# A change to a kernel

A Trainium2 kernel in Tile. Each change is traced through the code before it is run; then its result is given, and at the end why.

## The inputs

From the reference program:

~~~python
D_MODEL = 1024
BATCH = 1
SEQ = 512
DEPTH = 1
CHUNK = 64
N_META = 16
META_PAD = CHUNK - N_META
Q_BLOCK = 128
FOX_HEADS = 8
FOX_HEAD_DIM = 64
FOX_WIDTH = FOX_HEADS * FOX_HEAD_DIM
GDN_HEADS = 8
GDN_HEAD_DIM = 64
GDN_WIDTH = GDN_HEADS * GDN_HEAD_DIM
GDN_CONV = 4
D_FF = 2816
FFN_CONV = 3
IN_SPLITS = (3 * FOX_WIDTH, FOX_HEADS, 3 * GDN_WIDTH, GDN_WIDTH, GDN_HEADS, GDN_HEADS, 2 * D_MODEL)
IN_WIDTH = 3 * FOX_WIDTH + FOX_HEADS + 4 * GDN_WIDTH + 2 * GDN_HEADS + 2 * D_MODEL
RMS_EPS = 1e-6
NEG_INF = -1e30
kernel_name = "hybrid_fox_gdn_convffn_meta"
_first_inputs = setup_inputs
_narrow_inputs = setup_inputs
~~~

The reference program's inputs, by name, type and shape:

~~~text
x: float32 [1, 512, 1024]
meta_tokens: float32 [16, 1024]
w_in: float32 [1, 1024, 5656]
fgt_bias: float32 [1, 8]
gdn_conv_w: float32 [1, 4, 1536]
gdn_a_log: float32 [1, 8]
gdn_dt_bias: float32 [1, 8]
gdn_norm_w: float32 [1, 64]
gate_bias: float32 [1, 2048]
w_branch_fox: float32 [1, 512, 1024]
w_branch_gdn: float32 [1, 512, 1024]
w_out: float32 [1, 1024, 1024]
norm_mix_w: float32 [1, 1024]
norm_ffn_w: float32 [1, 1024]
ffn_w_up: float32 [1, 1024, 5632]
ffn_conv_w: float32 [1, 3, 5632]
ffn_conv_b: float32 [1, 5632]
ffn_w_down: float32 [1, 2816, 1024]
norm_final_w: float32 [1024]
~~~

## The kernel

This version passes the check below. Parts that the changes do not touch are left out, as marked.

~~~python
import math
from contextlib import ExitStack, nullcontext
import numpy as np
import concourse.bass as bass
import concourse.tile as tile
from concourse import mybir
from concourse._compat import with_exitstack
from concourse.bass_isa import ReduceOp
from concourse.masks import make_identity
F32 = mybir.dt.float32
F32R = mybir.dt.float32r
I32 = mybir.dt.int32
AF = mybir.ActivationFunctionType
ALU = mybir.AluOpType
AX = mybir.AxisListType
PSUM = bass.MemoryType.PSUM
DRAM = bass.MemoryType.DRAM
P = 128
D = 1024
KT = D // P
T = 528
NM = 16
OFF = 14
TO = T - OFF
SEQ = 512
DFF = 2816
FT = DFF // P
NCH = 9
C = 64
TP = NCH * C
EPS = 1e-6
GATES = list(range(8, 16)) + list(range(8))
TMPB = {'y': 2, 'cv': 2, 'th': 1, 'sq': 1}
SZB = 2
SOLVEP = 300
BF_A = 3
BFM = (0, 1, 3)
BPARTS = 1
INORDER = ()
W0K = 2
CC_AT = 1
N_WARM = 8
LAG = 0
X_AHEAD = 1
XPRIO = 1000
CSTQ = 1
MXC = 1
FQP = 200000
FXT = ("qf2", "kf2")
LATE = (1, 3, 2, 2)
BEHIND = 0
URGENT = 100000
FOXP = 100000
SOON_W = 200
SOON_E = 200
SOON_B = 100
F2B = 4
GRP = 4
N_EARLY = 11
N_FOX = 3
X_AT = 6
TAIL1 = [(2, 0, 6), (1, 0, 2)]
TAIL2 = [(1, 2, 6), (0, 0, 8)]
TAIL_N = 1
PLAN = "p0 m v0 p1 v1 v2 p2 p3 p4 p5 v3 p6 p7 p8 f t0 F F s0 f f f q0 f u0 k0 u1 w0 f s1 f f s2 s3 s4 s5 f a0 f f F F s6 a1 f s7 s8 f f"
NEG = -1e30
LN_EXP = "natural_log_exp_and_others"
PG_MIX, PG_FFN, PG_FIN, PG_GB, PG_SB, PG_AL, PG_NW = 0, 8, 16, 24, 40, 41, 49
PG_GC, PG_FC, PG_FB = 50, 98, 230
PG_N = 274
C_HM, C_PM, C_SG, C_SEL, C_M0, C_M1, C_HM2, C_R1, C_R2, C_AB = 0, 2, 6, 7, 39, 151, 279, 281, 409, 473
C_N = 601
AR = 104
T_X = 6 * 128
T_M = T_X + 5 * 2 * AR
@with_exitstack
def hybrid_block(ctx: ExitStack, tc: tile.TileContext, xT, w_in, w_bg, w_bf, w_out, w_up, w_down,
# ... lines 78 to 80 left out
    def note(name, ap):
        if dbg is not None:
            dbg(nc, name, ap)
    keep = ctx.enter_context(tc.tile_pool(name="keep", bufs=1))
    wraw = ctx.enter_context(tc.tile_pool(name="wraw", bufs=3))
    whi = ctx.enter_context(tc.tile_pool(name="whi", bufs=2))
    wlo = ctx.enter_context(tc.tile_pool(name="wlo", bufs=2))
    dram = ctx.enter_context(tc.tile_pool(name="dram", bufs=1, space=DRAM))
    mmp = ctx.enter_context(tc.tile_pool(name="mmp", bufs=3, space=PSUM))
    cst = keep.tile([P, C_N], F32, name="cst")
    prm = keep.tile([P, PG_N], F32, name="prm")
    ident = keep.tile([P, P], F32, name="ident")
    ones = keep.tile([P, P], F32, name="ones")
    epsb = keep.tile([P, 2], F32, name="epsb")
# ... lines 95 to 98 left out
    warm = mmp.tile([P, 512], F32, tag="mm", name="ps_warm")
    for i in range(N_WARM):
        pe.matmul(warm[:, 0:P], ident, ident, start=True, stop=True)
    def weights(src, k, name, eng=None, parts=1, cut=True):
        n = k * P
        raw = wraw.tile([P, 8 * P], F32, tag="raw", name=f"raw_{name}")
        hi = whi.tile([P, 8 * P], F32R, tag="hi", name=f"hi_{name}")
        lo = wlo.tile([P, 8 * P], F32R, tag="lo", name=f"lo_{name}")
        step = n // parts
        load = step if cut else n
        for a in range(0, n, load):
            nc.sync.dma_start(raw[:, a:a + load], src[:, a:a + load])
        with tc.high_priority(offset=SOON_W):
            for a in range(0, n, step):
                act.activation(hi[:, a:a + step], raw[:, a:a + step], AF.Copy)
                (eng or dve).tensor_tensor(lo[:, a:a + step], raw[:, a:a + step], hi[:, a:a + step].bitcast(F32), op=ALU.subtract)
        return hi, lo
    def product(ps, wh, wl, xh, xl, k0, k, a, b, first=True, last=True, w0=0):
        for i in range(k):
            ws = slice((w0 + i) * P, (w0 + i + 1) * P)
            pe.matmul(ps, wh[:, ws], xh[:, k0 + i, a:b], start=first and i == 0, stop=False)
            pe.matmul(ps, wh[:, ws], xl[:, k0 + i, a:b], start=False, stop=False)
            pe.matmul(ps, wl[:, ws], xh[:, k0 + i, a:b], start=False, stop=last and i == k - 1)
    def behind(eng):
        return tc.issue_after(next(i for i in reversed(nc.cur_bb.bb.instructions) if i.engine == eng.engine))
    def ln_exp_table():
        with behind(act):
            act.preload_act_table_set(LN_EXP)
    def norm_scale(pl, y, parts, n):
        v = pl.tile([P, n], F32, tag="nv", bufs=1, name="nv")
        t = pl.tile([P, n], F32, tag="nt", bufs=1, name="nt")
        for ps, a, b in parts:
            act.activation(y[:, a:b], ps, AF.Ln, scale=1.0 / D, bias=epsb[:, 0:1])
            dve.tensor_scalar(v[:, a:b], ps, 1.0 / D, EPS, op0=ALU.mult, op1=ALU.add)
        act.activation(y, y, AF.Exp, scale=-0.5)
        dve.tensor_tensor(t, y, y, op=ALU.mult)
        dve.scalar_tensor_tensor(t, t, -0.5, v, op0=ALU.mult, op1=ALU.mult)
        dve.scalar_tensor_tensor(y, t, 1.5, y, op0=ALU.add, op1=ALU.mult)
    ld = dram.tile([NCH, 4, P, C], F32, name="ld")
    xd = dram.tile([P, 32, 32], F32, name="xd")
    td = dram.tile([C, 32, 32], F32, name="td")
    x0d = dram.tile([8, 16, 16], F32, name="x0d")
    zd = dram.tile([4, P, TO], F32, name="zd")
    gd = dram.tile([16, P, TO], F32, name="gd")
    sd, rd = (dram.tile([4, 2, SEQ], F32, name=n) for n in ("sd", "rd"))
    qd = dram.tile([12, P, T], F32, name="qd")
    mix_ctx = ExitStack()
    mixp = mix_ctx.enter_context(tc.tile_pool(name="mixp", bufs=1, side="right"))
    gps_ctx = ExitStack()
    gps = gps_ctx.enter_context(tc.tile_pool(name="gps", bufs=1, space=PSUM))
    def bank(tag, name):
        return gps.tile([P, 512], F32, tag=tag, name=name, bufs=2 if tag == "a" else 3)
    ogT = mixp.tile([P, 4, TO], F32, name="ogT")
    proj_ctx = ExitStack()
    projp = proj_ctx.enter_context(tc.tile_pool(name="projp", bufs=1, side="right"))
    xh = projp.tile([P, KT, T], F32R, name="xh")
    xl = projp.tile([P, KT, T], F32R, name="xl")
    rstd = projp.tile([P, T], F32, name="rstd")
    rstdh = projp.tile([P, T], F32, name="rstdh")
    HALF = ((0, 264), (264, T))
    HALFO = ((OFF, OFF + 258), (OFF + 258, T))
    early = [(0, p) for p in range(4)] + [(1, g) for g in GATES[:N_EARLY]]
    early[X_AT:X_AT] = [(2, j) for j in range(3, 3 + N_FOX)]
    order, rest = list(range(9)), [(13, 17, 33)[kind] + i for kind, i in early]
    for step in PLAN.split():
        if step[0] in "fF":
            order += [rest.pop(0) for _ in range(int(step[1:] or 1))]
        elif step[0] in "vqkw":
            order.append({"v": 9, "q": 33, "k": 34, "w": 35}[step[0]] + int(step[1:]))
    assert not rest
    late_gates = [17 + g for g in GATES[N_EARLY:]]
    for p in range(4):
# ... lines 171 to 174 left out
    def w_in_tile(i):
        ready[i] = weights(w_in[i].rearrange("p k c -> p (k c)"), KT, f"in{i}", dve)
    def begin(i, halves, banks="mm"):
# ... lines 178 to 182 left out
        for h, (a, b) in enumerate(halves):
            tag = banks if isinstance(banks, str) else banks[h]
            ps = mmp.tile([P, 512], F32, tag="mm", name=f"ps_in{i}") if tag == "mm" else bank(tag, f"ps_in{i}")
# ... lines 186 to 191 left out
    def project(i, halves, evac):
        if i not in begun:
            begin(i, halves)
        with tc.high_priority(offset=SOON_E):
            for ps, a, b in begun.pop(i):
                evac(ps, a, b)
    with tc.tile_pool(name="inp", bufs=1) as inp:
        xr = inp.tile([P, KT, T], F32, name="xr")
        nc.scalar.dma_start(prm, par)
        w01, raw01 = [], []
        for i in range(2):
            raw01.append(wraw.tile([P, 8 * P], F32, tag="raw", name=f"raw_in{i}"))
            w01.append((inp.tile([P, 8 * P], F32R, name="hi_in0"), inp.tile([P, 8 * P], F32R, name="lo_in0")) if i == 0 else
                       (whi.tile([P, 8 * P], F32R, tag="hi", name="hi_in1"), wlo.tile([P, 8 * P], F32R, tag="lo", name="lo_in1")))
# ... lines 206 to 213 left out
        acc0 = inp.tile([P, T], F32, name="acc0")
        act.preload_act_table_set(LN_EXP)
        for k in range(KT):
# ... lines 217 to 228 left out
            sq = inp.tile([P, T], F32, tag="sq", bufs=3, name="sq") if k else acc0
# ... lines 230 to 232 left out
        for i, banks in enumerate((("mm", "mm"), ("mm", "b"))):
            begun[i] = [((mmp.tile([P, 512], F32, tag="mm", name=f"ps_in{i}") if t == "mm" else bank(t, f"ps_in{i}"))[:, :b - a], a, b)
# ... lines 235 to 253 left out
    fil = proj_ctx.enter_context(tc.tile_pool(name="fil", bufs=3, side="right"))
    gbh = projp.tile([P, 16], F32, name="gbh")
    dve.tensor_scalar(gbh, prm[:, PG_GB:PG_GB + 16], 0.5, None, op0=ALU.mult)
    def z_tile(p):
        zh = fil.tile([P, T], F32, tag="fil", name=f"z{p}")[:, 0:TO]
        th = fil.tile([P, T], F32, tag="fil", name=f"zt{p}")[:, 0:TO]
        def evac(ps, a, b):
            dve.tensor_tensor(zh[:, a - OFF:b - OFF], ps, rstdh[:, a:b], op=ALU.mult)
        project(13 + p, HALFO, evac)
        act.activation(th, zh, AF.Tanh)
        dve.scalar_tensor_tensor(zh, th, 1.0, zh, op0=ALU.add, op1=ALU.mult)
        nc.sync.dma_start(zd[p], zh)
    def gate_tile(i):
        gt = fil.tile([P, T], F32, tag="fil", name=f"g{i}")[:, 0:TO]
        def evac(ps, a, b):
            dve.tensor_tensor(gt[:, a - OFF:b - OFF], ps, rstdh[:, a:b], op=ALU.mult)
        project(17 + i, HALFO, evac)
        act.activation(gt, gt, AF.Tanh, bias=gbh[:, i:i + 1])
        nc.sync.dma_start(gd[i], gt)
    def fox_tile(j):
        t = fil.tile([P, T], F32, tag="fil", name=f"x{j}")
        o = OFF if j % 3 == 0 else 0
        def evac(ps, a, b):
            dve.tensor_tensor(t[:, a - o:b - o], ps, (rstd if j % 3 == 2 else rstdh)[:, a:b], op=ALU.mult)
        project(33 + j, HALF if o == 0 else HALFO, evac)
        nc.sync.dma_start(qd[j, :, 0:T - o], t[:, 0:T - o])
    fillers = [((z_tile, gate_tile, fox_tile)[kind], i) for kind, i in early] + [(gate_tile, g) for g in GATES[N_EARLY:]]
    def fill(n=1, behind=0):
        for _ in range(n):
            f, i = fillers.pop(0)
            with tc.high_priority(offset=-behind):
                f(i)
    KTL = [(0, 512, 0, 112, 0, 0), (112, 400, 112, 128, 512, 512), (240, 272, 240, 128, 912, 912),
           (368, 144, 256, 128, 1184, 1296), (496, 16, 496, 16, 1328, 1440)]
    NS, NP = 1344, 1456
    PHb, PLb = [], []
    class Fox:
        ks, qh, ql, vh, vl, vt = ({} for _ in range(6))
    fox = Fox()
    def fox_tiles(pl, pairs):
        ks = pl.tile([P, 2, T], F32R, name=f"ks{pairs[0]}")
        qh = pl.tile([P, 2, SEQ], F32R, name=f"qh{pairs[0]}")
        ql = pl.tile([P, 2, SEQ], F32R, name=f"ql{pairs[0]}")
        for h2 in range(2):
            pool.memset(ql[(1 - h2) * C:(2 - h2) * C, h2, :].bitcast(F32), 0.0)
        vh = pl.tile([P, 5, 3, C], F32R, name=f"vh{pairs[0]}")
        vl = pl.tile([P, 5, 3, C], F32R, name=f"vl{pairs[0]}")
        pool.tensor_copy(vh[:, :, 1, :], ones[:, 0:1].unsqueeze(2).broadcast_to([P, 5, C]))
        pool.memset(vl[:, :, 1, :].bitcast(F32), 0.0)
        for t in (vh, vl):
            pool.memset(t[:, 4, 0:3:2, :].bitcast(F32), 0.0)
        for p in pairs:
            fox.ks[p], fox.qh[p], fox.ql[p], fox.vh[p], fox.vl[p] = ks, qh, ql, vh, vl
            fox.vt[p] = pl.tile([NM, P], F32, name=f"vt{p}")
    def fox_q(p):
        qf = fox.tmp(f"qf{p}")
        QH, QL = fox.qh[p], fox.ql[p]
        def evac(ps, a, b):
            dve.tensor_tensor(qf[:, a - OFF:b - OFF], ps, rstdh[:, a:b], op=ALU.mult)
        if 0 < p and 3 * p < 3 + N_FOX:
            nc.sync.dma_start(qf[:, 0:TO], qd[3 * p, :, 0:TO])
        else:
            project(33 + 3 * p, HALFO, evac)
        pool.tensor_copy(fox.qt[:, p, :], qf[:, 0:2])
        for h2 in range(2):
            r, q = slice(h2 * C, (h2 + 1) * C), slice((1 - h2) * C, (2 - h2) * C)
            act.activation(QH[r, h2, :], qf[r, 2:TO], AF.Copy)
            act.activation(QH[q, h2, :], qf[r, 2:TO], AF.Copy)
            dve.tensor_tensor(QL[r, h2, :], qf[r, 2:TO], QH[r, h2, :].bitcast(F32), op=ALU.subtract)
    def fox_k(p):
        kf = fox.tmp(f"kf{p}")
        KS = fox.ks[p]
        def evac(ps, a, b):
            dve.tensor_tensor(kf[:, a:b], ps, rstdh[:, a:b], op=ALU.mult)
        if 0 < p and 3 * p + 1 < 3 + N_FOX:
            nc.sync.dma_start(kf[:, 0:T], qd[3 * p + 1, :, 0:T])
        else:
            project(34 + 3 * p, HALF, evac)
        pool.tensor_copy(fox.ktn[:, p, :], kf[:, 0:NM])
        for h2 in range(2):
            r, q = slice(h2 * C, (h2 + 1) * C), slice((1 - h2) * C, (2 - h2) * C)
            act.activation(KS[r, h2, 0:T], kf[r], AF.Copy)
            dve.tensor_tensor(KS[q, h2, 0:T], kf[r], KS[r, h2, 0:T].bitcast(F32), op=ALU.subtract)
    def fox_v(p):
        vf = fox.tmp(f"vf{p}")
        VH, VL = fox.vh[p], fox.vl[p]
        def evac(ps, a, b):
            dve.tensor_tensor(vf[:, a:b], ps, rstd[:, a:b], op=ALU.mult)
        if 0 < p and 3 * p + 2 < 3 + N_FOX:
            nc.sync.dma_start(vf[:, 0:T], qd[3 * p + 2, :, 0:T])
        else:
            project(35 + 3 * p, HALF, evac)
        pv = fox.bank("ps_fv")
        pw = fox.bank("ps_fw")
        for j in range(4):
            pe.transpose(pv[:, j * P:(j + 1) * P], vf[:, j * P:(j + 1) * P], ident)
        pe.transpose(pw[0:NM, 0:P], vf[:, SEQ:T], ident)
        act.activation(fox.vt[p], pv[0:NM, 0:P], AF.Copy)
        for ps, js, n in ((pv, slice(0, 4), P), (pw, slice(4, 5), NM)):
            src = ps[0:n, 0:(js.stop - js.start) * P].rearrange("p (j a c) -> p j a c", a=2, c=C)
            hi, lo = VH[0:n, js, 0:3:2, :], VL[0:n, js, 0:3:2, :]
            act.activation(hi, src, AF.Copy)
            dve.tensor_tensor(lo, src, hi.bitcast(F32), op=ALU.subtract)
    def fox_scores(p, h2):
        h, ks_, qh, ql = 2 * p + h2, fox.ks[p], fox.qh[p], fox.ql[p]
        s = fox.fx.tile([P, NS], F32, tag="s", bufs=2, name="s")
        mx = fox.pool.tile([P, SEQ], F32, tag="mx", bufs=fox.bufs, name="mx")
        for j, (c0, n, m0, dw, so, po) in enumerate(KTL):
            np_ = P if j < 4 else NM
            ps = fox.bank("ps_s")
            ks = slice(j * P, j * P + np_)
            pe.matmul(ps[0:np_, m0:], ks_[:, h2, ks], qh[:, h2, m0:], start=True, stop=False)
            pe.matmul(ps[0:np_, m0:], ks_[:, h2, ks], ql[:, h2, m0:], start=False, stop=True)
            nb = negc[0:np_, j, h:h + 1]
            mask = cst[0:np_, C_M0:C_M0 + dw] if j == 0 else cst[0:np_, C_M1:C_M1 + dw]
            dve.scalar_tensor_tensor(s[0:np_, so:so + dw], ps[0:np_, c0:c0 + dw], nb, mask,
                                     op0=ALU.add, op1=ALU.add)
            if n > dw:
                act.activation(s[0:np_, so + dw:so + n], ps[0:np_, c0 + dw:], AF.Identity, bias=nb)
            if j == 1:
                if MXC:
                    act.activation(mx[:, 0:c0], s[:, 0:c0], AF.Copy)
                else:
                    dve.tensor_copy(mx[:, 0:c0], s[:, 0:c0])
                dve.tensor_tensor(mx[:, c0:], s[:, c0:SEQ], s[:, so:so + n], op=ALU.max)
            elif j:
                dve.tensor_tensor(mx[0:np_, c0:], mx[0:np_, c0:], s[0:np_, so:so + n], op=ALU.max)
        mb = fox.pool.tile([P, SEQ], F32, tag="mb", bufs=fox.bufs, name="mb")
        pool.partition_all_reduce(mb, mx, P, ReduceOp.max)
        for j, (c0, n, m0, dw, so, po) in enumerate(KTL):
            np_ = P if j < 4 else NM
            dve.tensor_tensor(s[0:np_, so:so + n], s[0:np_, so:so + n], mb[0:np_, c0:], op=ALU.subtract)
        act.activation(s[:, 0:1328], s[:, 0:1328], AF.Exp, scale=0.5)
        act.activation(s[0:NM, 1328:], s[0:NM, 1328:], AF.Exp, scale=0.5)
        return s
    def fox_values(p, h2, s, den):
        VH, VL, PH, PL = fox.vh[p], fox.vl[p], PHb[h2], PLb[h2]
        r, q = slice(h2 * C, (h2 + 1) * C), slice((1 - h2) * C, (2 - h2) * C)
        for np_, a, b, po in ((P, 0, 1184, 0), (P, 1184, 1328, 1296), (NM, 1328, NS, 1440)):
            hi, lo = PH[0:np_, po:po + b - a], PL[0:np_, po:po + b - a]
            act.activation(hi, s[0:np_, a:b], AF.Copy)
            dve.tensor_tensor(lo, s[0:np_, a:b], hi.bitcast(F32), op=ALU.subtract)
        o = fps.tile([P, 512], F32, tag="o", bufs=2, name="ps_fo")
        vs = slice(h2, h2 + 2)
        for j, (c0, n, m0, dw, so, po) in enumerate(KTL):
            pr = slice(po - (c0 - m0), po + n)
            for t, (v, w) in enumerate(((VH, PH), (VH, PL), (VL, PH))):
                pe.matmul(o[:, m0:], v[:, j, vs, :].rearrange("p a c -> p (a c)"), w[:, pr],
                          start=j == 0 and t == 0, stop=j == 4 and t == 2)
        n = 1 if p < 3 else C
        act.activation(den[r.start:r.start + n], o[q.start:q.start + n], AF.Copy)
        act.activation(ofT[r, p, 2:], o[r], AF.Copy)
    with ExitStack() as gctx:
        gp = gctx.enter_context(tc.tile_pool(name="gp", bufs=1))
        subp = proj_ctx.enter_context(tc.tile_pool(name="sp", bufs=1, side="right"))
        ep_ctx = ExitStack()
        ep = ep_ctx.enter_context(tc.tile_pool(name="ep", bufs=1, side="right"))
        def tmp(tag, name):
            return ep.tile([P, T], F32, tag=tag, name=name, bufs=TMPB[tag])
        def main(ap):
            return ap.rearrange("p (n c) -> p n c", c=C)
        hmE = ep.tile([104, P], F32R, name="hmE")
        pool.memset(hmE.bitcast(F32), 0.0)
        dve.tensor_copy(hmE[0:40].rearrange("p (a b) -> p a b", b=C),
                        cst[0:40, C_HM:C_HM + 2].unsqueeze(2).broadcast_to([40, 2, C]))
        selR = ep.tile([P, 32], F32R, name="selR")
        pool.tensor_copy(selR, cst[:, C_SEL:C_SEL + 32])
        eA = gp.tile([P, 8], F32, name="eA")
        act.activation(eA, prm[:, PG_AL:PG_AL + 8], AF.Exp)
        sbs = gp.tile([72, 1], F32, name="sbs")
        dve.tensor_tensor(sbs, prm[0:72, PG_SB:PG_SB + 1], cst[0:72, C_SG:C_SG + 1], op=ALU.mult)
        VB = gp.tile([P, NCH, 4, C], F32, name="VB")
        R1, R2, KB, AB = [], [], [], ep.tile([104, 2, TP], F32R, name="AB")
        def chunk_constants():
            for i in range(2):
                r1 = ep.tile([104, 4, 2, C], F32R, name=f"r1_{i}")
                pool.tensor_tensor(r1, cst[0:104, C_R1:C_R1 + 128].rearrange("p (b c) -> p b c", b=2).unsqueeze(1).broadcast_to([104, 4, 2, C]),
                                   cst[0:104, C_PM:C_PM + 4].unsqueeze(2).unsqueeze(3).broadcast_to([104, 4, 2, C]), op=ALU.mult)
                R1.append(r1)
                r2 = ep.tile([104, 2, C], F32R, name=f"r2_{i}")
                pool.tensor_tensor(r2, cst[0:104, C_R2:C_R2 + C].unsqueeze(1).broadcast_to([104, 2, C]),
                                   cst[0:104, C_HM2:C_HM2 + 2].unsqueeze(2).broadcast_to([104, 2, C]), op=ALU.mult)
                R2.append(r2)
                kb = ep.tile([P, 4, P], F32, name=f"kb_{i}")
# ... lines 438 to 444 left out
        def evac_small(ps, a, b):
            t = VB.rearrange("p a b c -> p (a b c)")[:, 512 + a:512 + b]
            dve.tensor_tensor(t[0:72, :b - a], ps[0:72, :], rstd[0:72, a:b], op=ALU.mult)
            sc, bi = cst[0:72, C_SG:C_SG + 1], sbs
            if a == 0:
                act.activation(xs[:, 0:NM], t[0:72, 0:NM], AF.Identity, scale=sc, bias=bi)
                act.activation(xs[:, P:P + 248], t[0:72, NM:264], AF.Identity, scale=sc, bias=bi)
            else:
                act.activation(xs[:, P + 248:], t[0:72, :264], AF.Identity, scale=sc, bias=bi)
        project(0, HALF, evac_small)
        W = 5 * 24
# ... lines 456 to 476 left out
        LA = gp.tile([P, NCH, 4, 2, C], F32, name="LA")
# ... lines 478 to 481 left out
        X = tab[:, T_X:T_M].rearrange("p (j w r) -> p j w r", w=2, r=AR)
# ... lines 483 to 486 left out
        before = og[:, at + 240:at + 272].rearrange("p (j h) -> p j h", h=8)
        dve.scalar_tensor_tensor(g, sp2, -1.0, eA.unsqueeze(1).broadcast_to([P, 5, 8]), op0=ALU.mult, op1=ALU.mult)
        dve.tensor_copy(before[:, 0], sp0[:, 0])
        for j in range(1, 4):
            dve.tensor_tensor(before[:, j], before[:, j - 1], sp0[:, j], op=ALU.add)
        negc = mixp.tile([P, 5, 8], F32, name="negc")
# ... lines 493 to 502 left out
        cd = gp.tile([P, 4, NCH], F32, name="cd")
        for h2 in range(2):
# ... lines 505 to 512 left out
        tokf = gp.tile([P, 5, 2, 8], F32, name="tokf")
        act.activation(tokf[:, :, 0, :], sp1, AF.Exp, scale=-1.0)
        def token_log(kind, ss, sc):
            row, bi = xs[0:8], epsb[0:8, kind:kind + 1]
            act.activation(row[:, 0:NM], ss[0][0:8, 0:NM], AF.Ln, scale=sc, bias=bi)
            act.activation(row[:, P:P + 256], ss[0][0:8, NM:CUT], AF.Ln, scale=sc, bias=bi)
            act.activation(row[:, P + 256:], ss[1][0:8, 0:256], AF.Ln, scale=sc, bias=bi)
            ps = bank("a", "ps_l")
            for j in range(5):
                pe.transpose(ps[:, j * 8:(j + 1) * 8], row[:, j * P:(j + 1) * P], ident[0:8, 0:8])
            return ps[:, 0:40].rearrange("p (j h) -> p j h", h=8)
        def to_rows(w, parts, n):
            for t, c in parts:
                hi = X[:, :, w, c:c + 8]
                dve.tensor_copy(hi.bitcast(F32R), t)
                dve.tensor_tensor(X[:, :, w, c + 32:c + 40].bitcast(F32R), t, hi, op=ALU.subtract)
            ps, pm = bank("a", "ps_x"), bank("a", "ps_xm")
            for j in range(1, 5):
                pe.transpose(ps[0:n, (j - 1) * P:j * P], X[:, j, w, 0:n], ident)
            pe.transpose(pm[0:n, 0:P], X[:, 0, w, 0:n], ident)
            act.activation(AB[0:n, w, C:], ps[0:n, :], AF.Copy)
            act.activation(AB[0:n, w, 0:NM], pm[0:n, 0:NM], AF.Copy)
        kq = gp.tile([P, 4, 2, NCH, C], F32, name="kq")
        pool.memset(kq[:, :, :, 0, NM:], 0.0)
        pool.memset(VB[:, 0], 0.0)
        CUT = NM + 256
        def gdn_tile(kind, pair, ss=None):
            idx = kind * 4 + pair
            y = tmp("y", f"y{idx}")
            def evac(ps, a, b):
                dve.tensor_tensor(y[:, a:b], ps, rstdh[:, a:b], op=ALU.mult)
# ... lines 544 to 552 left out
            if kind == 2:
                dve.scalar_tensor_tensor(a, th, 1.0, a, op0=ALU.add, op1=ALU.mult)
                return a
            d0, d1 = kq[:, pair, kind, 0, 0:NM], kq[:, pair, kind, 1:, :]
            dve.scalar_tensor_tensor(d0, th[:, 0:NM], 1.0, a[:, 0:NM], op0=ALU.add, op1=ALU.mult)
            dve.scalar_tensor_tensor(d1, main(th[:, NM:]), 1.0, main(a[:, NM:]), op0=ALU.add, op1=ALU.mult)
            sq = tmp("sq", f"sq{idx}")
            sqh, sql = (subp.tile([P, 1024], F32R, tag=t, name=n)[:, 0:T] for t, n in (("LS", f"sqh{idx}"), ("X", f"sql{idx}")))
# ... lines 561 to 565 left out
            for i, t in enumerate((sqh, sql)):
                first, last = pair == 0 and i == 0, pair == 3 and i == 1
                pe.matmul(ss[0][0:8, 0:CUT], sel, t[:, 0:CUT], start=first, stop=last)
                pe.matmul(ss[1][0:8, 0:256], sel, t[:, CUT:], start=first, stop=last)
        def v_tile(p):
            v = gdn_tile(2, p)
            for m, w in ((4, P), (1, NM)):
# ... lines 573 to 576 left out
                for i in range(2 if w == P else 1):
                    ns, r, w2 = slice(1 + i, NCH, 2) if w == P else slice(0, 1), slice(i * C, i * C + min(w, C)), min(w, C)
                    for h2 in range(2):
                        dve.tensor_tensor(VB[h2 * C:h2 * C + w2, ns, p, :],
                                          pv[r, 0:m * P].rearrange("p (n h c) -> p n h c", h=2, c=C)[:, :, h2, :],
                                          tokf[r, 1:5, 0, 2 * p + h2].unsqueeze(2).broadcast_to([w2, m, C]) if w == P else
                                          tokf[0:w2, 0:1, 0, 2 * p + h2].unsqueeze(2).broadcast_to([w2, m, C]), op=ALU.mult)
        if CC_AT < 0:
            with behind(pool):
# ... lines 586 to 605 left out
        def chunk_pre(n):
# ... lines 607 to 618 left out
            dx = ep.tile([P, 512], F32, tag="dx", bufs=2, name="dx")
# ... lines 620 to 622 left out
            ex = ep.tile([P, 512], F32, tag="ex", bufs=2, name="ex")
# ... lines 624 to 629 left out
            if n % 2 == 0 and n < NCH - 1:
# ... lines 631 to 633 left out
                for i in range(2):
                    kt = gp.tile([P, 4, C], F32, tag="kt", bufs=NCH - 1, name="kt")
                    ptv = pt[i * C:(i + 1) * C].rearrange("p (a b c) -> p a b c", b=2, c=C)
                    tr = slice(0, C) if n + i == 0 or (n + i) % 2 else slice(C, P)
                    for h2 in range(2):
                        f = tokf[tr, (n + i + 1) // 2, 1, h2:8:2].unsqueeze(2).broadcast_to([C, 4, C])
                        dve.tensor_tensor(kt[h2 * C:(h2 + 1) * C], ptv[:, :, h2, :], f, op=ALU.mult)
                    KTn.append(kt)
# ... lines 642 to 644 left out
        def solve(L, Y, m, sub):
            np_ = L.shape[0]
            pool.memset(Y, 0.0)
            pool.memset(Y.rearrange("p a b -> p (a b)")[:, 0::m + 1], 1.0)
            for j in range(m - 1):
                w = m - 1 - j
                t = sub()[0:np_, 0:(j + 1) * w].rearrange("p (a b) -> p a b", b=w)
                dve.tensor_tensor(t, L[:, j, j + 1:].unsqueeze(1).broadcast_to([np_, j + 1, w]),
                                  Y[:, 0:j + 1, j:j + 1].broadcast_to([np_, j + 1, w]), op=ALU.mult)
                dve.tensor_tensor(Y[:, 0:j + 1, j + 1:], Y[:, 0:j + 1, j + 1:], t, op=ALU.subtract)
        def solve_meta():
            L0, X0 = (subp.tile([P, 1024], F32, tag=t, name=n)[0:8, 0:256].rearrange("p (a b) -> p a b", b=16)
                      for t, n in (("LS", "L0"), ("X", "X0")))
            for h2 in range(2):
                nc.sync.dma_start(L0[h2 * 4:h2 * 4 + 4], ld[0, :, h2 * C:h2 * C + 16, 0:16])
            solve(L0, X0, 16, lambda: subp.tile([P, 256], F32, tag="sub", name="sub0"))
            nc.sync.dma_start(x0d, X0)
            for h2 in range(2):
                nc.sync.dma_start(LA[h2 * C:h2 * C + 16, 0, :, 0, 0:16],
                                  x0d[h2 * 4:h2 * 4 + 4].rearrange("m s c -> s m c"))
        TZ = gp.tile([P, 32, 32], F32, name="TZ")
        def solve_blocks(_):
            LS, X = (subp.tile([P, 1024], F32, tag=n, name=n).rearrange("p (a b) -> p a b", b=32) for n in ("LS", "X"))
# ... lines 668 to 670 left out
            with tc.high_priority(offset=SOLVEP):
                solve(LS, X, 32, lambda: subp.tile([P, 256], F32, tag="sub", name="sub"))
# ... lines 673 to 699 left out
        S = gp.tile([P, 4, C], F32, name="S")
        ssn_, rsn_, rsv_ = (gp.tile([P, 3, 3, 4], F32, name=n) for n in ("ssn", "rsn", "rsv"))
        rst_ = gp.tile([P, 3, 3, 4], F32, name="rst")
        ON = []
        def heads(ps, o, lhsT, rhs, pairs, start=True, stop=True):
            for p in pairs:
                for h2 in range(2):
                    rows = slice(h2 * C, (h2 + 1) * C)
                    pe.matmul(ps[rows, o + p * C:o + (p + 1) * C], lhsT(rows, p), rhs[rows, p, :],
                              start=start is True or start == p, stop=stop, skip_group_check=start is not True)
        def chunk_step(n):
            p1, p2 = bank("b", "ps_1"), bank("b", "ps_2")
            kt = KTn[n] if n < NCH - 1 else None
            vn = gp.tile([P, 4, C], F32, tag="vn", bufs=2, name="vn")
            scd = r = None
            if n:
                r = gp.tile([P, 4, C], F32, tag="r", bufs=2, name="r")
                if n < NCH - 1:
                    scd = gp.tile([P, 4, C], F32, tag="scd", bufs=2, name="scd")
                    dve.tensor_tensor(scd, S, cd[:, :, n:n + 1].broadcast_to([P, 4, C]), op=ALU.mult)
            with tc.high_priority(offset=URGENT):
                for g in range(0, 4, GRP):
                    pairs, ps, pc = range(g, g + GRP), slice(g, g + GRP), slice(g * C, (g + GRP) * C)
                    if n:
                        heads(p1, 0, lambda rows, p: kq[rows, p, 0, n, :], S, pairs)
                        dve.tensor_tensor(r[:, ps], VB[:, n, ps], p1[:, pc].rearrange("p (a b) -> p a b", b=C), op=ALU.subtract)
                    heads(p1, 256, lambda rows, p: LA[rows, n, p, 0, :], r if n else VB[:, 0], pairs)
                    if n:
                        heads(p2, 0, lambda rows, p: kq[rows, p, 1, n, :], S, pairs, start=0, stop=False)
                    act.activation(vn[:, ps].rearrange("p a b -> p (a b)"), p1[:, 256 + g * C:256 + (g + GRP) * C], AF.Copy)
                    if n < NCH - 1:
                        heads(p1, 0, lambda rows, p: kt[rows, p, :], vn, pairs)
                        src = p1[:, pc].rearrange("p (a b) -> p a b", b=C)
                        if n:
                            dve.tensor_tensor(S[:, ps], scd[:, ps], src, op=ALU.add)
                        else:
                            dve.tensor_copy(S[:, ps], src)
            heads(p2, 0, lambda rows, p: LA[rows, n, p, 1, :], vn, range(4), start=None if n else 0)
            o = gp.tile([P, 256], F32, tag="o", bufs=4, name="o")
            act.activation(o, p2[:, 0:256], AF.Copy)
            sq = gp.tile([P, 256], F32, tag="osq", name="osq")
# ... lines 741 to 743 left out
        def chunk_norm(i):
            ssn, rsn, rsv, t = (t[:, i] for t in (ssn_, rsn_, rsv_, rst_))
            dve.tensor_scalar(rsv, ssn, 1.0 / C, EPS, op0=ALU.mult, op1=ALU.add)
            dve.tensor_scalar(t.bitcast(I32), rsv.bitcast(I32), 1, None, op0=ALU.logical_shift_right)
            dve.tensor_scalar(rsn.bitcast(I32), t.bitcast(I32), -1.0, float(0x5f3759df), op0=ALU.mult, op1=ALU.add)
            for _ in range(3):
                dve.tensor_tensor(t, rsn, rsn, op=ALU.mult)
                dve.scalar_tensor_tensor(t, t, -0.5, rsv, op0=ALU.mult, op1=ALU.mult)
                dve.scalar_tensor_tensor(rsn, t, 1.5, rsn, op0=ALU.add, op1=ALU.mult)
        def chunk_out(n):
            o = ON[n]
            o3 = o.rearrange("p (a b) -> p a b", b=C)
            dve.tensor_tensor(o3, o3, rsn_[:, n // 3, n % 3, :].unsqueeze(2).broadcast_to([P, 4, C]), op=ALU.mult)
            po = bank("a", "ps_o")
            for j in range(2):
                pe.transpose(po[:, j * P:(j + 1) * P], o[:, j * P:(j + 1) * P], ident)
            lo, w, first = (0, 2, OFF) if n == 0 else (2 + (n - 1) * C, C, 0)
            sz = gp.tile([P, 4, C], F32, tag="sz", bufs=SZB, name="sz")[:, :, 0:w]
            nc.sync.dma_start(sz, zd[:, :, lo:lo + w].rearrange("q p c -> p q c"))
            dve.scalar_tensor_tensor(ogT[:, :, lo:lo + w],
                                     po[:, 0:256].rearrange("p (a b) -> p a b", b=C)[:, :, first:first + w],
                                     prm[:, PG_NW:PG_NW + 1], sz, op0=ALU.mult, op1=ALU.mult)
        def pre(n):
            chunk_pre(n)
            nc.sync.dma_start(ld[n].rearrange("q p c -> p q c"), LA[:, n, :, 0, :])
        def scan(n):
            chunk_step(n)
            if n >= 3:
                chunk_out(n - 3)
            if n % 3 == 2:
                chunk_norm(n // 3)
        def later(f):
            def g(n):
                with behind(pe):
                    f(n)
            return g
        def first_scores(h2):
            scores[0, h2] = fox_scores(0, h2)
        def spare(n):
            fill(n, BEHIND)
        fx = None
        scores = {}
        for step in PLAN.split():
            n = int(step[1:] or (step[0] in "fF"))
            if fx is None and step[0] in "qs":
                ep_ctx.close()
                fx_ctx = ExitStack()
                fx = fx_ctx.enter_context(tc.tile_pool(name="fx", bufs=1, side="right", reuse_waits="tile"))
                fox_tiles(fx, [0])
                fox.qt = fx.tile([P, 4, 2], F32, name="qt")
                fox.ktn = fx.tile([P, 4, NM], F32, name="ktn")
                fox.fx, fox.pool, fox.bufs = fx, fx, 1
                fox.tmp = lambda name: fx.tile([P, T], F32, tag="tmp", bufs=2, name=name)
                fox.bank = lambda name: bank("a", name)
            {"p": pre, "v": v_tile, "m": lambda _: solve_meta(), "t": solve_blocks, "u": later(join_blocks), "s": scan,
             "f": spare, "F": later(spare), "q": fox_q, "k": fox_k, "w": fox_v, "a": first_scores}[step[0]](n)
        for n in range(6, 9):
            chunk_out(n)
        note("ogT", ogT.rearrange("p a b -> p (a b)"))
    gps_ctx.close()
    ofp = ctx.enter_context(tc.tile_pool(name="ofp", bufs=1, reuse_waits="tile"))
    ofT = ofp.tile([P, 4, TO], F32, name="ofT")
    with ExitStack() as fctx:
        fp = fctx.enter_context(tc.tile_pool(name="fp", bufs=1, reuse_waits="tile"))
        f2 = fctx.enter_context(tc.tile_pool(name="f2", bufs=F2B, reuse_waits="tile"))
        fps_ctx = ExitStack()
        fps = fps_ctx.enter_context(tc.tile_pool(name="fps", bufs=1, space=PSUM, reuse_waits="tile"))
        fox_tiles(fp, [1, 3])
        for p in (2,):
            fox.ks[p], fox.qh[p], fox.ql[p], fox.vh[p], fox.vl[p] = (t[0] for t in (fox.ks, fox.qh, fox.ql, fox.vh, fox.vl))
            fox.vt[p] = fp.tile([NM, P], F32, name=f"vt{p}")
        for i in range(2):
            ph = fp.tile([P, NP], F32R, name=f"ph{i}")
            pl = fp.tile([P, NP], F32R, name=f"pl{i}")
            for t in (ph, pl):
                pool.memset(t[:, 1184:1296].bitcast(F32), 0.0)
                pool.memset(t[:, 1440:].bitcast(F32), 0.0)
            PHb.append(ph)
            PLb.append(pl)
        fox.pool, fox.bufs = fp, 2
        fox.tmp = lambda name: (fox.fx.tile([P, T], F32, tag="tmp", bufs=2, name=name) if name in FXT
                                else f2.tile([P, T], F32, tag="tmp", name=name))
        fox.bank = lambda name: fps.tile([P, 512], F32, tag="s", bufs=3, name=name)
        fox.bank("ps_first")
        nm = fp.tile([48, 4, 2], F32, name="nm")
        st = fp.tile([48, 4, 2], F32, name="st")
        pool.memset(st, 0.0)
        for h2 in range(2):
            dve.tensor_tensor(nm[h2 * 32:h2 * 32 + NM],
                               negc[0:NM, 0].rearrange("p (a b) -> p a b", b=2)[:, :, h2].unsqueeze(2).broadcast_to([NM, 4, 2]),
                               cst[0:NM, C_M1 + OFF:C_M1 + NM].unsqueeze(1).broadcast_to([NM, 4, 2]), op=ALU.add)
        def first_queries():
            tq = fps.tile([P, 512], F32, tag="o", bufs=2, name="ps_t")
            for p in range(4):
                for h2 in range(2):
                    r, k = slice(h2 * C, (h2 + 1) * C), slice(h2 * 32, h2 * 32 + NM)
                    pe.matmul(tq[k, p * 2:p * 2 + 2], fox.ktn[r, p, :], fox.qt[r, p, :], start=True, stop=True)
            for h2 in range(2):
                k = slice(h2 * 32, h2 * 32 + NM)
                dve.tensor_tensor(st[k], tq[k, 0:8].rearrange("p (a q) -> p a q", q=2), nm[k], op=ALU.add)
            pe.transpose(tq[0:8, 64:112], st.rearrange("p a q -> p (a q)"), ident[0:48, 0:48])
            s = tq[0:8, 64:112].rearrange("p (h k) -> p h k", k=NM)[:, 0:3:2]
            pt = fp.tile([8, 2, NM], F32, name="pt")
            red = fp.tile([8, 2, 2], F32, name="red")
            dve.tensor_reduce(red[:, 0], s, axis=AX.X, op=ALU.max)
            dve.tensor_tensor(pt, s, red[:, 0].unsqueeze(2).broadcast_to([8, 2, NM]), op=ALU.subtract)
            act.activation(pt, pt, AF.Exp, scale=0.5)
            dve.tensor_reduce(red[:, 1], pt, axis=AX.X, op=ALU.add)
            dve.reciprocal(red[:, 1], red[:, 1])
            dve.tensor_tensor(pt, pt, red[:, 1].unsqueeze(2).broadcast_to([8, 2, NM]), op=ALU.mult)
            for h2 in range(2):
                pe.transpose(tq[0:NM, 128 + h2 * 8:136 + h2 * 8], pt[:, h2], ident[0:8, 0:8])
            pk = fp.tile([NM, 2, 4, 2], F32, name="pk")
            dve.tensor_copy(pk.rearrange("p h a q -> p (h a q)"), tq[0:NM, 128:144])
            for h2 in range(2):
                r = slice(h2 * C, (h2 + 1) * C)
                for p in range(4):
                    pe.matmul(tq[r, 192 + p * 2:194 + p * 2], fox.vt[p][:, r], pk[:, h2, p], start=True, stop=True)
            dve.tensor_copy(ofT[:, :, 0:2], tq[:, 192:200].rearrange("p (a b) -> p a b", b=2))
        def fox_pair(p):
            if p:
                fox_q(p)
                fox_k(p)
                fox_v(p)
            if p == 3:
                with tc.high_priority(offset=FQP):
                    first_queries()
            den = fp.tile([P, SEQ], F32, tag="den", bufs=2, name="den")
            with tc.high_priority(offset=FOXP):
                for h2 in range(2):
                    fox_values(p, h2, scores[p, h2] if (p, h2) in scores else fox_scores(p, h2), den)
            o = ofT[:, p, 2:]
            if p < 3:
                nc.sync.dma_start(sd[p], den[0:P:C])
                rc = fp.tile([P, 8], F32, tag="rc", name="rc")
                nc.sync.dma_start(rc, sd[p].rearrange("h (k c) -> (h k) c", c=8))
                dve.reciprocal(rc, rc)
                nc.sync.dma_start(rd[p].rearrange("h (k c) -> (h k) c", c=8), rc)
                for h2 in range(2):
                    nc.sync.dma_start(den[h2 * C:(h2 + 1) * C], rd[p, h2:h2 + 1].broadcast_to([C, SEQ]))
                dve.tensor_tensor(o, o, den, op=ALU.mult)
                return
            with tc.high_priority(offset=FOXP):
                pd, pb = fox.bank("ps_d"), fox.bank("ps_b")
                for j in range(4):
                    pe.transpose(pd[:, j * P:j * P + C + 1], den[0:C + 1, j * P:(j + 1) * P], ident[0:C + 1, 0:C + 1])
                rc = fp.tile([P, 4, 2], F32, tag="rc", name="rc")
                dve.reciprocal(rc, pd.rearrange("p (a b) -> p a b", b=P)[:, :, 0:P:C])
                for j in range(4):
                    for h2 in range(2):
                        pe.matmul(pb[h2 * C:(h2 + 1) * C, j * P:(j + 1) * P], rc[:, j, h2:h2 + 1].broadcast_to([P, C]), ident,
                                  start=True, stop=True)
            divide = lambda a, b: dve.tensor_tensor(o[:, a:b], o[:, a:b], pb[:, a:b], op=ALU.mult)
            with tc.high_priority(offset=FOXP):
                divide(0, 256)
            return divide
        for p in range(4):
            last_divide = fox_pair(p)
# ... lines 902 to 906 left out
    def split(hi, lo, src):
        act.activation(hi, src, AF.Copy)
        dve.tensor_tensor(lo, src, hi.bitcast(F32), op=ALU.subtract)
    HO = ((0, 258), (258, TO))
    rb_ctx = ExitStack()
    b2 = rb_ctx.enter_context(tc.tile_pool(name="b2", bufs=3, side="right", reuse_waits="tile"))
    rb = rb_ctx.enter_context(tc.tile_pool(name="rb", bufs=1, side="right", reuse_waits="tile"))
    mg = rb.tile([P, KT, TO], F32, name="mg")
    ogl, ogh = (rb.tile([P, 4, TO], F32R, name=n) for n in ("ogl", "ogh"))
    def btmp(name):
        return b2.tile([P, TO], F32, tag="tmp", name=name)
    pairs_of_tiles = {}
    def branch_weights(src, name, e):
        if e % 2 == 0:
            pairs_of_tiles[name] = weights(src[e // 2].rearrange("p k c -> p (k c)"), 8, f"{name}{e}", None, BPARTS, False)
        return *pairs_of_tiles[name], e % 2 * 4
    for p in range(4):
        split(ogh[:, p], ogl[:, p], ogT[:, p])
    for e in range(KT):
# ... lines 926 to 928 left out
        for a, b in HO:
            ps = mmp.tile([P, 512], F32, tag="mm", name="ps_bg")
# ... lines 931 to 933 left out
    late = ctx.enter_context(tc.tile_pool(name="late", bufs=1, reuse_waits="tile"))
    uh = late.tile([P, KT, TO], F32R, name="uh")
    ul = late.tile([P, KT, TO], F32R, name="ul")
    h2 = late.tile([P, KT, TO], F32, name="h2")
    rstd2 = late.tile([P, TO], F32, name="rstd2")
    for k in range(KT):
        nc.sync.dma_start(h2[:, k, :], xT[:, k, OFF:])
    with ExitStack() as bctx:
        bp = bctx.enter_context(tc.tile_pool(name="bp", bufs=1, reuse_waits="tile"))
        rf = rb_ctx.enter_context(tc.tile_pool(name="rf", bufs=1, side="right", reuse_waits="tile"))
        ofl, ofh = (rf.tile([P, 4, TO], F32R, name=n) for n in ("ofl", "ofh"))
        mh, ml = (bp.tile([P, KT, TO], F32R, name=n) for n in ("mh", "ml"))
        for p in range(4):
            if p < 3:
                split(ofh[:, p], ofl[:, p], ofT[:, p])
            else:
                with tc.high_priority(offset=FOXP):
                    split(ofh[:, p, 0:258], ofl[:, p, 0:258], ofT[:, p, 0:258])
                    with behind(dve):
                        last_divide(256, SEQ)
                    split(ofh[:, p, 258:], ofl[:, p, 258:], ofT[:, p, 258:])
        begun_bf = {}
        for e in range(BF_A):
            w = branch_weights(w_bf, "bf", e)
            pss = [mmp.tile([P, 512], F32, tag="mm", name="ps_bf") if 2 * e + i in BFM else fox.bank("ps_bf") for i in range(2)]
# ... lines 959 to 962 left out
        for e in range(KT):
# ... lines 964 to 966 left out
            for i, (a, b) in enumerate(HO):
# ... lines 968 to 970 left out
                else:
                    ps = mmp.tile([P, 512], F32, tag="mm", name="ps_bf")
# ... lines 973 to 978 left out
        lps = ctx.enter_context(tc.tile_pool(name="lps", bufs=5, space=PSUM, reuse_waits="tile"))
        def lbank(name):
            return lps.tile([P, 512], F32, tag="l", name=name)
        acc = bp.tile([P, TO], F32, name="acc2")
# ... lines 983 to 999 left out
        for a, b in HO:
            ps = mmp.tile([P, 512], F32, tag="mm", name="ps_n2")[:, :b - a]
# ... lines 1002 to 1008 left out
    with ExitStack() as uctx:
        ap = uctx.enter_context(tc.tile_pool(name="ap", bufs=1, reuse_waits="tile"))
        u2 = uctx.enter_context(tc.tile_pool(name="u2", bufs=9, reuse_waits="tile"))
        fh = ap.tile([P, FT, SEQ], F32R, name="fh")
        fl = ap.tile([P, FT, SEQ], F32R, name="fl")
        def utmp(name):
            return u2.tile([P, TO], F32, tag="tmp", name=name)
        def up_tile(i):
# ... lines 1017 to 1022 left out
            w = prm[:, PG_FC + 3 * i:PG_FC + 3 * i + 3]
            o = utmp(f"v{i}")[:, 0:SEQ]
            act.activation(o, y[:, 2:], AF.Identity, scale=w[:, 2:3], bias=prm[:, PG_FB + i:PG_FB + i + 1])
            dve.scalar_tensor_tensor(o, y[:, 1:TO - 1], w[:, 1:2], o, op0=ALU.mult, op1=ALU.add)
            dve.scalar_tensor_tensor(o, y[:, 0:SEQ], w[:, 0:1], o, op0=ALU.mult, op1=ALU.add)
            return o
        for f in range(FT):
            g = up_tile(2 * f)
# ... lines 1031 to 1036 left out
        acc = ap.tile([P, SEQ], F32, name="acc3")
        rstd3 = ap.tile([P, SEQ], F32, name="rstd3")
        def down_weights(e, c):
            k0, kn = ((0, 8), (8, 8), (16, 6))[c]
            return k0, kn, weights(w_down[e, :, k0:k0 + kn].rearrange("p k c -> p (k c)"), kn, f"dn{e}_{c}")
        def residual(e, ps, a, b):
            h3 = h2[:, e, 2 + a:2 + b]
            dve.tensor_tensor(h3, h3, ps, op=ALU.add)
            if e == 0:
                act.activation(acc[:, a:b], h3, AF.Square)
            else:
                sq = utmp("sq3")[:, 0:b - a]
                act.activation(sq, h3, AF.Square)
                if e < KT - 1 or a == 0:
                    pool.tensor_tensor(acc[:, a:b], acc[:, a:b], sq, op=ALU.add)
            act.activation(h3, h3, AF.Copy, scale=prm[:, PG_FIN + e:PG_FIN + e + 1])
            return sq if e else None
        ln_exp_table()
        for e in range(KT - 1):
            ps = mmp.tile([P, 512], F32, tag="mm", name="ps_dn")
            for c in range(3):
                k0, kn, (wh, wl) = down_weights(e, c)
                product(ps, wh, wl, fh, fl, k0, kn, 0, SEQ, first=c == 0, last=c == 2)
            residual(e, ps, 0, SEQ)
        dw = {}
        def last_half(a, b, parts):
            for c, i, n in parts:
                if c not in dw or (a and c == 0):
                    dw[c] = down_weights(KT - 1, c)
                k0, kn, (wh, wl) = dw[c]
                first, last = (c, i) == (2 if a else 0, 0), (c, i + n) == ((0, 8) if a else (2, 6))
                product(ps[a], wh, wl, fh, fl, k0 + i, n, a, b, first=first, last=last, w0=i)
        def scaled(i, a, b):
            h3 = h2[:, 2 * i:2 * i + 2, 2 + a:2 + b]
            dve.tensor_tensor(h3, h3, rstd3[:, a:b].unsqueeze(1).broadcast_to([P, 2, b - a]), op=ALU.mult)
            (nc.sync if i % 2 else nc.scalar).dma_start(out[:, 2 * i:2 * i + 2, a:b], h3)
        ps = {a: mmp.tile([P, 512], F32, tag="mm", name="ps_dn")[:, 0:256] for a in (0, 256)}
        pn = {}
        last_half(0, 256, [(0, 0, 8), (1, 0, 8), (2, 0, 6)])
        pn[0] = mmp.tile([P, 512], F32, tag="mm", name="ps_n3")[:, 0:256]
        last_half(256, SEQ, TAIL1)
        with tc.high_priority():
            residual(KT - 1, ps[0], 0, 256)
            with behind(pe):
                pe.matmul(pn[0], ones, acc[:, 0:256], start=True, stop=True)
            norm_scale(u2, rstd3[:, 0:256], [(pn[0], 0, 256)], 256)
        for i in range(TAIL_N):
            scaled(i, 0, 256)
        pn[256] = mmp.tile([P, 512], F32, tag="mm", name="ps_n3")[:, 0:256]
        pe.matmul(pn[256], ones, acc[:, 256:SEQ], start=True, stop=False)
        last_half(256, SEQ, TAIL2)
        with tc.high_priority():
            sq = residual(KT - 1, ps[256], 256, SEQ)
            pe.matmul(pn[256], ones, sq, start=False, stop=True)
        for i in range(TAIL_N, 4):
            with behind(dve):
                scaled(i, 0, 256)
        with tc.high_priority():
            norm_scale(u2, rstd3[:, 256:], [(pn[256], 0, 256)], 256)
        for i in range(4):
            scaled(i, 256, SEQ)
def _tiles(w):
    k, n = w.shape
    return np.ascontiguousarray(w.reshape(k // P, P, n // P, P).transpose(2, 1, 0, 3))
def _twos(t):
    n, p, k, m = t.shape
    return np.ascontiguousarray(t.reshape(n // 2, 2, p, k, m).transpose(0, 2, 1, 3, 4).reshape(n // 2, p, 2 * k, m))
def _cols(v):
    return v.reshape(-1, P).T
def _constants():
    r = np.arange(P)
    live = (r % 32) < 8
    hm = (live[:, None] & ((r % 2)[:, None] == np.arange(2))).astype(np.float32)
    pm = (live[:, None] & (((r % 8) // 2)[:, None] == np.arange(4))).astype(np.float32)
    sg = np.where(r < 64, -1.0, 1.0).astype(np.float32)[:, None]
    sel = (np.arange(8)[None, None, :] == 2 * np.arange(4)[None, :, None] + (r // C)[:, None, None])
    s, c = (r % C)[:, None], np.arange(C)[None, :]
    rows = np.concatenate([np.arange(8, 32), np.arange(40, 64), np.arange(72, 88)])
    mask = np.zeros((P, 2, C))
    mask[rows] = np.stack([np.where(s[:C] < c, 0.0, NEG), np.where(s[:C] <= c, 0.0, NEG)], 1)
    pick = np.zeros((P, C))
    pick[rows] = np.eye(C)
    pm[rows], hm2 = 1.0, hm.copy()
# ... lines 1120 to 1130 left out
    abt = np.tile(ab[:AR].transpose(2, 1, 0), (2, 1, 1))
    tabs = [*sums, np.tile(abt[:, None], (1, 5, 1, 1)).reshape(P, -1), t < NM]
    return [np.ascontiguousarray(np.concatenate([q.astype(np.float32) for q in p], 1)) for p in (parts, tabs)]
def layout(inputs):
    a = {k: np.asarray(v) for k, v in inputs.items()}
# ... lines 1136 to 1143 left out
    fox = [w[:, j * 512 + p * P:j * 512 + (p + 1) * P] for p in range(4) for j in range(3)]
# ... lines 1145 to 1152 left out
    sb[64:72, 0] = a["gdn_dt_bias"][0]
    al = np.broadcast_to(a["gdn_a_log"][0], (P, 8))
    nw = np.concatenate([a["gdn_norm_w"][0]] * 2)[:, None]
    par = np.concatenate([_cols(a["norm_mix_w"][0]), _cols(a["norm_ffn_w"][0]), _cols(a["norm_final_w"]),
                          _cols(a["gate_bias"][0]), sb, al, nw, gcw, fc, fb], 1)
    return {
        "xT": np.ascontiguousarray(x.T.reshape(KT, P, T).transpose(1, 0, 2)),
        "w_in": _tiles(w_in),
# ... lines 1161 to 1169 left out
_INS = ["xT", "w_in", "w_bg", "w_bf", "w_out", "w_up", "w_down", "par", "consts", "tabs"]
def kernel(**inputs):
    import concourse.bacc as bacc
    from concourse.bass_utils import run_bass_kernel_spmd
    nc = bacc.Bacc("TRN2", target_bir_lowering=False, num_devices=1)
    arrays = layout(inputs)
    args = [nc.dram_tensor(n, arrays[n].shape, F32, kind="ExternalInput").ap() for n in _INS]
    out = nc.dram_tensor("out", (P, KT, SEQ), F32, kind="ExternalOutput").ap()
    with tile.TileContext(nc, schedule_with_timeline_sim=True) as tc:
        hybrid_block(tc, *args, out)
    r = run_bass_kernel_spmd(nc, [arrays], core_ids=[0])
    got = r.results[0]["out"]
    return np.ascontiguousarray(got.transpose(2, 1, 0).reshape(1, SEQ, D))
~~~

## The check

Each version is built for the chip and then run in the instruction-level simulator with its race detector on. The run must end, and the outputs must be finite and agree with the reference within bounds. A version can fail by a data race, a semaphore race, a deadlock, NaN or inf, wrong values, a read of memory that it has not written, or a refusal by the build. The simulator fills memory that was never written with NaN and refuses most reads of bytes that still belong to an earlier tile. Tile gives a tile its slot at its first write; tiles of one tag take their slots in the order in which the code first writes them, while other ready work may be reordered; a deadlock over slots is found when the kernel is built.

## Change 1, to the kernel above

~~~diff
--- before.py
+++ after.py
@@ -336,13 +336,15 @@
             dve.tensor_tensor(KS[q, h2, 0:T], kf[r], KS[r, h2, 0:T].bitcast(F32), op=ALU.subtract)
     def fox_v(p):
         vf = fox.tmp(f"vf{p}")
-        VH, VL = fox.vh[p], fox.vl[p]
         def evac(ps, a, b):
             dve.tensor_tensor(vf[:, a:b], ps, rstd[:, a:b], op=ALU.mult)
         if 0 < p and 3 * p + 2 < 3 + N_FOX:
             nc.sync.dma_start(vf[:, 0:T], qd[3 * p + 2, :, 0:T])
         else:
             project(35 + 3 * p, HALF, evac)
+        return vf
+    def fox_vt(p, vf):
+        VH, VL = fox.vh[p], fox.vl[p]
         pv = fox.bank("ps_fv")
         pw = fox.bank("ps_fw")
         for j in range(4):
@@ -796,7 +798,7 @@
                 fox.tmp = lambda name: fx.tile([P, T], F32, tag="tmp", bufs=2, name=name)
                 fox.bank = lambda name: bank("a", name)
             {"p": pre, "v": v_tile, "m": lambda _: solve_meta(), "t": solve_blocks, "u": later(join_blocks), "s": scan,
-             "f": spare, "F": later(spare), "q": fox_q, "k": fox_k, "w": fox_v, "a": first_scores}[step[0]](n)
+             "f": spare, "F": later(spare), "q": fox_q, "k": fox_k, "w": lambda p: fox_vt(p, fox_v(p)), "a": first_scores}[step[0]](n)
         for n in range(6, 9):
             chunk_out(n)
         note("ogT", ogT.rearrange("p a b -> p (a b)"))
@@ -864,14 +866,17 @@
             if p:
                 fox_q(p)
                 fox_k(p)
-                fox_v(p)
+                vf = fox_v(p)
             if p == 3:
                 with tc.high_priority(offset=FQP):
                     first_queries()
             den = fp.tile([P, SEQ], F32, tag="den", bufs=2, name="den")
             with tc.high_priority(offset=FOXP):
                 for h2 in range(2):
-                    fox_values(p, h2, scores[p, h2] if (p, h2) in scores else fox_scores(p, h2), den)
+                    s = scores[p, h2] if (p, h2) in scores else fox_scores(p, h2)
+                    if p and not h2:
+                        fox_vt(p, vf)
+                    fox_values(p, h2, s, den)
             o = ofT[:, p, 2:]
             if p < 3:
                 nc.sync.dma_start(sd[p], den[0:P:C])
~~~

### Trace

1. The diff, hunk by hunk.
   - Hunk 1: `fox_v(p)` now ends with `return vf`. The transposes into `pv`/`pw`, the write of `fox.vt[p]` and the VH/VL writes move to `fox_vt(p, vf)`. Touched: the `tmp` slot of `vf`, PSUM banks from `fox.bank`, SBUF tiles `vt`, `vh`, `vl`.
   - Hunk 2: the plan's `w` becomes `fox_vt(p, fox_v(p))`.
   - Hunk 3: `fox_pair` keeps `vf = fox_v(p)` in place, and calls `fox_vt(p, vf)` after the scores of `h2 == 0`, before `fox_values(p, 0, ...)`, inside `high_priority(offset=FOXP)`.

2. Plan step `w`. Only `w1` occurs in PLAN, preceded by `q0` and `k0`; `int(step[1:] ...)` makes n = 1 for `w1`, and `q0`, `k0` give 0. Is pair 1 then handled here while `fox_tiles(fx, [0])` holds only pair 0? The printed string is "q0 f u0 k0 u1 w0", so the step is `w0` and the `1` belongs to `u1`. This corrects the first reading: n = 0, `fox_vt(0, fox_v(0))` issues the old sequence in the old order, and `vt[0]`, `vh[0]`, `vl[0]` are written as before.

3. Names in `fox_pair`. For p = 0 `vf` is never bound; `if p and not h2` is false, so it is not used. For p = 1..3 `vf` is bound under `if p`. `s` is local. Closed by those guards.

4. Slots of `vf`. `fox.tmp` sends `vf1`, `vf2`, `vf3` to f2, tag `tmp`, 4 buffers; `qf2`, `kf2` go to fx. Sequence in f2: qf1, kf1, vf1, vf2, qf3, kf3, vf3. Can a later holder block the release of `vf1`? Its last readers, the transposes, now follow the five score tiles of (1,0), which take no `tmp` slot. The fifth f2 tile, `qf3`, needs one of the four slots to be freed, such as qf1's, whose readers come in `fox_q(1)`. No cycle.

5. PSUM tag `s`, 3 buffers. For p = 1, scores (1,0) write five `ps_s` banks, each released by its mask add and Identity copy. `ps_fv`, `ps_fw` come next, released by the Copy and subtract reads, then the scores of (1,1). Each release precedes the next demand in code order, except that `ps_fv` is still held when `ps_fw` is first written; with 3 buffers this closes too.

6. VH/VL sharing. Pair 3 shares tiles with pair 1 and pair 2 with pair 0. `fox_vt(2)` writes after `fox_values(0, 1)` in the code, and `fox_vt(3)` after `fox_values(1, 1)`, so the write-after-read dependency is on the right side. `fox_values(p, 0)` follows `fox_vt(p)`, so its matmuls read the new pair.

7. `fox.vt`. Who reads it besides its writer? `first_queries` does: `pe.matmul(tq[r, 192 + p * 2:194 + p * 2], fox.vt[p][:, r], pk[:, h2, p], start=True, stop=True)` with `for p in range(4)`. It is called from `if p == 3:`, before the `den` allocation and before the h2 loop. Walking the writers at that moment:
   - `vt[0]`: written at `w0`.
   - `vt[1]`: written in `fox_pair(1)`, through `fox_vt(1, vf)`.
   - `vt[2]`: written in `fox_pair(2)`.
   - `vt[3]`: its only printed write is `act.activation(fox.vt[p], pv[0:NM, 0:P], AF.Copy)`, now inside `fox_vt(3, vf)`, traced after `first_queries` and after `fox_scores(3, 0)`.

8. Could anything else have filled `vt[3]`? `fox_tiles(fp, [1, 3])` only creates it by `pl.tile([NM, P], F32, name=f"vt{p}")`; its memsets cover `ql`, `vl` and the tail of `vh`. The name gives a tag of its own, distinct from `vt1`. Could the scheduler put the write first? Dependencies follow traced accesses, so the read precedes the write and the later Copy becomes a write after that read; the priority offsets do not reverse it. The tile has no written bytes, and indeed no slot, when the PE matmuls with p = 3 (both h2) use [16, 64] of it as stationary operand. If bytes were taken at all, they would be unwritten NaN or another tile's data, landing in `tq[:, 198:200]` and then `ofT[:, 3, 0:2]`.

9. The other inputs of `first_queries`: `qt[:, 3]` and `ktn[:, 3]` are written by `fox_q(3)` and `fox_k(3)`, still ahead of it. Only `vt[3]` is missing.

10. Weighing. The slot, bank and sharing questions close. The read of `vt[3]` before its only write is fixed by code order on every schedule. The forecast is a refusal of a read of never-written memory; NaN in the output would be the later form of the same fault.

Verdict before the run: it reads memory that it has not written, or goes out of bounds (chance of passing: 3 in 100).

### Result

The version read memory that it had not written, or went out of bounds.

~~~text
RuntimeError: Attempt to read data for sbuf tensor vt3_3934 (id: 389) accessed memory that's potentially conflicting with
  - kq_467 (line 537, id: 50)
~~~

## Trying a fix

Step 7 found this: the refused tensor `vt3_3934` (id 389) is `fox.vt[3]`, read by `first_queries` before `fox_vt(3, vf)` writes it. `kq_467` (line 537, id 50) is the earlier tile whose bytes the read hits. The call must follow `fox_vt(3, vf)`, whose delay stays.

~~~diff
--- before.py
+++ after.py
@@ -868,7 +868,4 @@
                 fox_k(p)
                 vf = fox_v(p)
-            if p == 3:
-                with tc.high_priority(offset=FQP):
-                    first_queries()
             den = fp.tile([P, SEQ], F32, tag="den", bufs=2, name="den")
             with tc.high_priority(offset=FOXP):
@@ -877,4 +874,7 @@
                     if p and not h2:
                         fox_vt(p, vf)
+                        if p == 3:
+                            with tc.high_priority(offset=FQP):
+                                first_queries()
                     fox_values(p, h2, s, den)
             o = ofT[:, p, 2:]
~~~

All four `vt` tiles are then written in code order before `first_queries` reads them. Its bank `tq` still precedes both pair 3 banks of tag `o`, so that order over 2 buffers is unchanged, and no tile is added. The nested priority context and the later use of `qt` and `ktn` are new, but both tiles are already written and `fx` is still used by the scores. A fault hidden among left-out lines is the remaining risk. Chance of passing: 90 in 100.

The patched version passed the check.

The run confirms that pair 3's only missing order was writer before reader; the patched version was not run on a chip. The patch cures the fault and keeps the later `fox_vt` for pairs 1 to 3. It gives up `first_queries()` ahead of `fox_scores(3, 0)` in the code. Moving only the matmuls on `fox.vt[p]` and the copy into `ofT` is another place to mend, untested.

## Why change 1 failed

The deciding rule comes from the code's order together with the stated check: a tile gets its slot at its first write, and Tile does not make a read traced before that write wait for it. Before the change, `fox_v(3)` wrote the tile before `first_queries()` was called. A chip would be harmed too (not run): the matmul would take leftover bytes into `ofT[:, 3, 0:2]`, which the later split feeds onward.

The trace in hindsight. The forecast of the failing version was right, by the right cause. Steps 7 and 8 decided it: the reader over all four pairs, and the one writer now traced later.

Step 2 first said "Only `w1` occurs in PLAN"; the step is `w0`, and the step itself corrects this.

Step 5 is false in "each released by its mask add and Identity copy": for j = 4, n = dw = 16, so `if n > dw` fails and only the mask add reads that bank; four of the five have both readers. Its conclusion stands, and the patched version, which keeps the banks in that order, passed.

The result settles step 8's open choice: the refusal named an overlap with another tile. Step 10's "never-written memory" still fits the tile that was read.

To carry over. When part of a helper is moved later past another call, list every tile the moved part writes and every reader of the values it writes there, including a reader that loops over all pairs from inside one pair's turn; the moved write must still be traced before the earliest of them.
